# A change to a kernel

A Trainium2 kernel in Tile for eight cores. Each change is traced through the code before it is run; then its result is given, and at the end why.

## The reference

~~~python
import jax, jax.numpy as jnp
from jax import lax
import numpy as np
D_MODEL = 1024
BATCH = 1
SEQ = 1024
DEPTH = 1
D_RNN = D_MODEL
RG_HEADS = 4
RG_BLOCK = D_RNN // RG_HEADS
RG_C = 8.0
CONV4_WIDTH = 4
D_CONV = D_MODEL
CONV3_WIDTH = 3
D_FF = ((8 * D_MODEL + 3 * 256 - 1) // (3 * 256)) * 256
PLE_DIM = 256
EPS = 1e-6
IN_SPLITS = (D_RNN, D_RNN, D_CONV, D_CONV, D_CONV, D_MODEL, D_MODEL)
W_IN = sum(IN_SPLITS)
IN_OFFSETS = tuple(int(v) for v in np.cumsum(IN_SPLITS)[:-1])
kernel_name = "hybrid_rglru_shortconv_block"
def rmsnorm(x, g):
    xf = x.astype(jnp.float32)
    y = xf * lax.rsqrt(jnp.mean(xf * xf, axis=-1, keepdims=True) + EPS)
    return (y * g.astype(jnp.float32)).astype(x.dtype)
def causal_depthwise_conv(x, w):
    k_w = w.shape[0]
    t = x.shape[1]
    xp = jnp.pad(x, ((0, 0), (k_w - 1, 0), (0, 0)))
    y = xp[:, 0:t] * w[0]
    for k in range(1, k_w):
        y = y + xp[:, k:k + t] * w[k]
    return y
def block_diag_linear(x, w, b):
    bsz, t, _ = x.shape
    xh = x.reshape(bsz, t, RG_HEADS, RG_BLOCK)
    y = jnp.einsum("bthi,hij->bthj", xh, w) + b
    return y.reshape(bsz, t, RG_HEADS * RG_BLOCK)
def rg_lru(x, w_r, b_r, w_i, b_i, lam):
    r = jax.nn.sigmoid(block_diag_linear(x, w_r, b_r).astype(jnp.float32))
    i = jax.nn.sigmoid(block_diag_linear(x, w_i, b_i).astype(jnp.float32))
    log_a = -RG_C * r * jax.nn.softplus(-lam.astype(jnp.float32))
    a = jnp.exp(log_a)
    mult = jnp.sqrt(-jnp.expm1(2.0 * log_a))
    u = mult * (i * x.astype(jnp.float32))
    def step(h, au):
        a_t, u_t = au
        h = a_t * h + u_t
        return h, h
    h0 = jnp.zeros((x.shape[0], x.shape[2]), jnp.float32)
    _, hs = lax.scan(step, h0, (jnp.swapaxes(a, 0, 1), jnp.swapaxes(u, 0, 1)))
    return jnp.swapaxes(hs, 0, 1).astype(x.dtype)
def hybrid_layer(x, p_i, g_mix, w_in, conv4_w, conv4_b, w_rg_r, b_rg_r, w_rg_i, b_rg_i,
                 lru_lambda, conv3_w, w_out, g_ffn, w_gate_up, w_down, g_ple, w_ple_gate, w_ple):
    h = rmsnorm(x, g_mix)
    z = h @ w_in
    rnn_x, rnn_y, conv_b, conv_c, conv_x, gate_rnn, gate_conv = jnp.split(z, IN_OFFSETS, axis=-1)
    rnn_x = causal_depthwise_conv(rnn_x, conv4_w) + conv4_b
    y_rnn = jax.nn.gelu(rnn_y) * rg_lru(rnn_x, w_rg_r, b_rg_r, w_rg_i, b_rg_i, lru_lambda)
    y_conv = conv_b * causal_depthwise_conv(conv_c * conv_x, conv3_w)
    merged = jax.nn.sigmoid(gate_rnn) * y_rnn + jax.nn.sigmoid(gate_conv) * y_conv
    x = x + merged @ w_out
    h = rmsnorm(x, g_ffn)
    g, u = jnp.split(h @ w_gate_up, 2, axis=-1)
    x = x + (jax.nn.silu(g) * u) @ w_down
    gate = jax.nn.sigmoid(rmsnorm(x, g_ple) @ w_ple_gate)
    x = x + gate * (p_i @ w_ple)
    return x
def setup_float32(seed: int = 0) -> dict:
    key = jax.random.key(0)
    ks = jax.random.split(key, 20)
    def nrm(k, shape, fan_in):
        return jax.random.normal(k, shape, jnp.float32) * (fan_in ** -0.5)
    def gain(k, shape):
        return 1.0 + 0.05 * jax.random.normal(k, shape, jnp.float32)
    def bias(k, shape):
        return 0.02 * jax.random.normal(k, shape, jnp.float32)
    x = jax.random.normal(ks[0], (BATCH, SEQ, D_MODEL), jnp.float32)
    p = jax.random.normal(ks[1], (DEPTH, BATCH, SEQ, PLE_DIM), jnp.float32)
    g_mix = gain(ks[2], (DEPTH, D_MODEL))
    w_in = nrm(ks[3], (DEPTH, D_MODEL, W_IN), D_MODEL)
    conv4_w = nrm(ks[4], (DEPTH, CONV4_WIDTH, D_RNN), CONV4_WIDTH)
    conv4_b = bias(ks[5], (DEPTH, D_RNN))
    w_rg_r = nrm(ks[6], (DEPTH, RG_HEADS, RG_BLOCK, RG_BLOCK), RG_BLOCK)
    b_rg_r = bias(ks[7], (DEPTH, RG_HEADS, RG_BLOCK))
    w_rg_i = nrm(ks[8], (DEPTH, RG_HEADS, RG_BLOCK, RG_BLOCK), RG_BLOCK)
    b_rg_i = bias(ks[9], (DEPTH, RG_HEADS, RG_BLOCK))
    a_c = jax.random.uniform(ks[10], (DEPTH, D_RNN), jnp.float32, minval=0.9, maxval=0.999)
    a0 = a_c ** (1.0 / RG_C)
    lru_lambda = jnp.log(a0) - jnp.log1p(-a0)
    conv3_w = nrm(ks[11], (DEPTH, CONV3_WIDTH, D_CONV), CONV3_WIDTH)
    w_out = nrm(ks[12], (DEPTH, D_MODEL, D_MODEL), D_MODEL)
    g_ffn = gain(ks[13], (DEPTH, D_MODEL))
    w_gate_up = nrm(ks[14], (DEPTH, D_MODEL, 2 * D_FF), D_MODEL)
    w_down = nrm(ks[15], (DEPTH, D_FF, D_MODEL), D_FF)
    g_ple = gain(ks[16], (DEPTH, D_MODEL))
    w_ple_gate = nrm(ks[17], (DEPTH, D_MODEL, D_MODEL), D_MODEL)
    w_ple = nrm(ks[18], (DEPTH, PLE_DIM, D_MODEL), PLE_DIM)
    g_final = gain(ks[19], (D_MODEL,))
    return {"x": x, "p": p, "g_mix": g_mix, "w_in": w_in, "conv4_w": conv4_w,
            "conv4_b": conv4_b, "w_rg_r": w_rg_r, "b_rg_r": b_rg_r, "w_rg_i": w_rg_i,
            "b_rg_i": b_rg_i, "lru_lambda": lru_lambda, "conv3_w": conv3_w, "w_out": w_out,
            "g_ffn": g_ffn, "w_gate_up": w_gate_up, "w_down": w_down, "g_ple": g_ple,
            "w_ple_gate": w_ple_gate, "w_ple": w_ple, "g_final": g_final}
def reference_float32(x, p, g_mix, w_in, conv4_w, conv4_b, w_rg_r, b_rg_r, w_rg_i, b_rg_i,
              lru_lambda, conv3_w, w_out, g_ffn, w_gate_up, w_down, g_ple, w_ple_gate,
              w_ple, g_final):
    for i in range(DEPTH):
        x = hybrid_layer(x, p[i], g_mix[i], w_in[i], conv4_w[i], conv4_b[i], w_rg_r[i],
                         b_rg_r[i], w_rg_i[i], b_rg_i[i], lru_lambda[i], conv3_w[i], w_out[i],
                         g_ffn[i], w_gate_up[i], w_down[i], g_ple[i], w_ple_gate[i], w_ple[i])
    return rmsnorm(x, g_final)
_drawn_inputs = setup_float32
def setup_float32(seed=0):
    import zlib
    import numpy as np
    out = dict(_drawn_inputs(seed))
    spreads = {}
    factors = {'b_rg_r': 62.554, 'b_rg_i': 38.711, 'g_ple': 7.587}
    for name, (base, spread) in spreads.items():
        noise = np.random.default_rng([zlib.crc32(name.encode()), seed]).standard_normal(out[name].shape)
        drawn = base * np.exp(spread * noise) if base else spread * noise
        out[name] = __import__('jax').numpy.asarray(drawn.astype(out[name].dtype))
    for name, factor in factors.items():
        out[name] = (out[name] * factor).astype(out[name].dtype)
    return out
def setup_inputs():
    return {k: jnp.asarray(v).astype(jnp.bfloat16) for k, v in setup_float32(0).items()}
def reference(**inputs):
    out = reference_float32(**{k: v.astype(jnp.float32) for k, v in inputs.items()})
    return jax.tree.map(lambda v: v.astype(jnp.bfloat16), out)
~~~

## The kernel

This version passes the check below. Lines that stand in the diff are not repeated here, as marked.

~~~python
from contextlib import ExitStack
from concourse import mybir, bass
from concourse.masks import make_identity
from concourse.libnrt import PhysicalAddress, get_dma_mask_from_physical, logical_to_physical_core_id
from concourse.replica_groups import get_hbm_peer
BF = mybir.dt.bfloat16
F32 = mybir.dt.float32
ALU = mybir.AluOpType
ACT = mybir.ActivationFunctionType
ET = mybir.EngineType
EPS = 1e-6
GROUPS = [list(range(8))]
HALF = 512
TOK = 64
FFH = 1408
CHUNKS = ((0, 512), (512, 512), (1024, 384))
def input_shard_spec():
    own = ("core_a", "core_b", "hbm")
    return {
        "w_rg_r": (None, None, None, "hbm"),
        "w_rg_i": (None, None, None, "hbm"),
# ... lines 22 to 27 stand in the diff
    }
def kernel(tc, ins, outs):
# ... lines 30 to 35 stand in the diff
        wpool = es.enter_context(tc.sbuf_pool(name="wts", bufs=1))
        spool = es.enter_context(tc.sbuf_pool(name="stream", bufs=2))
        psum = es.enter_context(tc.psum_pool(name="psum", bufs=1))
        es.enter_context(tc.manual_schedule(engines={ET.PE, ET.Activation, ET.SP, ET.DVE, ET.Pool}))
        def mm_tile(name):
            return psum.tile([128, 512], F32, name=name, tag="mm", bufs=4)
        def aux_tile(name):
            return psum.tile([128, 512], F32, name=name, tag="aux", bufs=2)
        def tp_f32(name):
            return psum.tile([128, 512], F32, name=name, tag="tp", bufs=2)
        def tp_tile(name, shape):
            return psum.tile(shape, BF, name=name, tag="tp", bufs=2)
        rowsA = cpool.tile([32, 128], BF, name="rowsA")
        dve.memset(rowsA[:], 0.0)
        rowsG = cpool.tile([8, 128], BF, name="rowsG")
        rowsC = cpool.tile([16, 128], BF, name="rowsC")
        dve.memset(rowsC[:], 0.0)
        expo = cpool.tile([128, 2], F32, name="expo")
        dve.memset(expo[:], -0.5)
        mone = cpool.tile([128, 1], F32, name="mone")
        dve.memset(mone[:], -1.0)
        ident = cpool.tile([128, 128], BF, name="ident")
        make_identity(nc, ident[:])
        pairs = {}
        for kf in (1, 4):
            pairs[kf] = cpool.tile([128, 128], F32, name=f"pair{kf}")
            dve.memset(pairs[kf][:], 0.0)
            for a in range(2):
# ... lines 64 to 71 stand in the diff
        def ld(out, in_, limit=896 * 1024, after=None):
            q = sp.dma_start(out=out, in_=in_)
            ahead = 0
            for other, size in reversed(queue):
                if ahead + size > limit:
                    tc.add_manual_dep(
                        q.ins, other.ins.name,
                        mybir.DependencyInfo(mybir.DependencyClass.Sync, mybir.DependencyReason.DATA),
                        reason="bound the loads in flight")
                    break
                ahead += size
            if after is not None:
                tc.add_manual_dep(
                    q.ins, after.ins.name,
                    mybir.DependencyInfo(mybir.DependencyClass.Sync, mybir.DependencyReason.DATA),
                    reason="let a broadcast go first")
            size = 2
            for n in out.shape:
                size *= n
            queue.append((q, size))
        x_ap = ins["x"][0]
        xt = p1.tile([128, 1024], BF, name="xt")
        for s in range(2):
            ld(xt[s * TOK:(s + 1) * TOK, :], x_ap[bass.ds(pid * TOK + s * HALF, TOK), :])
        act.dma_start(out=rowsG[:], in_=ins["g_mix"][0].rearrange("(k p) -> k p", p=128))
        act.dma_start(out=rowsA[8:9, :], in_=ins["lru_lambda"][:, :])
        pool.dma_start(out=rowsA[9:13, :], in_=ins["conv4_w"][0])
        pool.dma_start(out=rowsA[13:14, :], in_=ins["conv4_b"][:, :])
        pool.dma_start(out=rowsA[14:17, :], in_=ins["conv3_w"][0])
        pool.dma_start(out=rowsA[17:18, :], in_=ins["b_rg_r"][0])
        pool.dma_start(out=rowsA[18:19, :], in_=ins["b_rg_i"][0])
        win = {}
        w_in = ins["w_in"][0].rearrange("(k p) c -> p k c", p=128)
        def load_win(name, blk, idx, after=None):
            win[name] = p1.tile([128, 8, 128], BF, name="win_" + name)
            ld(win[name][:], w_in[:, :, bass.ds(idx * 128 + blk * 1024, 128)], after=after)
        xs = []
        def load_xs(s):
            t = cpool.tile([128, 512], BF, name=f"xs{s}")
            for c in range(2):
                ld(t[c * 64:(c + 1) * 64, :],
                   x_ap[bass.ds(pid * TOK + s * HALF, TOK), c * 512:(c + 1) * 512])
            xs.append(t)
        load_win("Xw", 0, pid)
        load_win("C", 3, pid)
        xbuf = p1.tile([128, 3 + 1024], BF, name="xbuf")
        vbuf = p1.tile([128, 2 + 1024], BF, name="vbuf")
        for t, n in ((xbuf, 3), (vbuf, 2)):
            dve.memset(t[:, 0:n], 0.0)
        hzero = cpool.tile([128, 1], F32, name="hzero")
        dve.memset(hzero[:], 0.0)
        hprev = [hzero[:]]
        def ft(name):
            return p1.tile([128, 512], F32, name=name, tag="f", bufs=5)
        def bt(name):
            return p1.tile([128, 512], BF, name=name, tag="b", bufs=7)
        colsA = cpool.tile([128, 32], F32, name="colsA")
        colsC = cpool.tile([128, 16], F32, name="colsC")
        def columns(rows, cols, n):
            t = tp_tile("tpr", [128, n])
            pe.transpose(t[:], rows[:], ident[0:n, 0:n])
            dve.tensor_copy(cols[:], t[:])
        lam = colsA[:, 8:9]
        w4 = [colsA[:, 9 + i:10 + i] for i in range(4)]
        b4 = colsA[:, 13:14]
        w3 = [colsA[:, 14 + i:15 + i] for i in range(3)]
        hb = cpool.tile([128, 2], F32, name="hb")
        gcol = {"g_ffn": colsC[:, 0:8].rearrange("p (c j) -> p j c", c=2),
                "g_ple": colsC[:, 8:16].rearrange("p (c j) -> p j c", c=2)}
        lt = cpool.tile([128, 8], F32, name="lt")
        l2 = cpool.tile([128, 4], F32, name="l2")
        cc = cpool.tile([128, 2], F32, name="cc")
        def decay():
            act.activation(lt[:, 1:2], lam, ACT.Abs)
            act.activation(lt[:, 2:3], lt[:, 1:2], ACT.Exp, scale=-1.0)
            pool.tensor_scalar(lt[:, 3:4], lt[:, 2:3], 1.0, None, op0=ALU.add)
            act.activation(lt[:, 4:5], lt[:, 3:4], ACT.Ln)
            pool.tensor_scalar(lt[:, 5:6], lt[:, 3:4], -1.0, 1e-30, op0=ALU.add, op1=ALU.max)
            pool.tensor_tensor(lt[:, 6:7], lt[:, 5:6], mone[:], op=ALU.pow)
            pool.tensor_tensor(l2[:, 0:1], lt[:, 4:5], lt[:, 6:7], op=ALU.mult)
            pool.tensor_scalar(l2[:, 1:2], lt[:, 3:4], 1.0, None, op0=ALU.is_equal)
            pool.tensor_tensor(l2[:, 0:1], l2[:, 0:1], l2[:, 1:2], op=ALU.add)
            pool.tensor_tensor(l2[:, 2:3], l2[:, 0:1], lt[:, 2:3], op=ALU.mult)
            pool.tensor_scalar(l2[:, 3:4], lam, -1.0, 0.0, op0=ALU.mult, op1=ALU.max)
            pool.tensor_tensor(lt[:, 7:8], l2[:, 2:3], l2[:, 3:4], op=ALU.add)
            pool.tensor_scalar(cc[:, 0:1], lt[:, 7:8], -4.0, None, op0=ALU.mult)
            pool.tensor_scalar(cc[:, 1:2], lt[:, 7:8], 4.0, None, op0=ALU.mult)
        xT = [[p1.tile([128, 8, 4, TOK], BF, name=f"xT{h}{hf}") for hf in range(2)] for h in range(2)]
        xh = [[p1.tile([128, 4, TOK], BF, name=f"xh{h}{hf}") for hf in range(2)] for h in range(2)]
        def block(h, name, hfs=(0, 1), ps=None):
            ps = mm_tile("ps" + name) if ps is None else ps
            for hf in hfs:
                for k in range(4):
                    pe.matmul(ps[:], win[name][:, hf * 4 + k, :], xT[h][hf][:, :, k, :],
                              start=(hf == 0 and k == 0), stop=(hf == 1 and k == 3))
            return ps
        def conv4(h):
            lo = h * 512
            b = xbuf
            a0 = ft("cva")
            dve.tensor_scalar(a0[:], b[:, lo:lo + 512], w4[0], b4, op0=ALU.mult, op1=ALU.add)
            for j in range(1, 4):
                a1 = ft("cvb") if j < 3 else p1.tile([128, 512], BF, name="xc", tag="xc", bufs=2)
                dve.scalar_tensor_tensor(a1[:], b[:, lo + j:lo + j + 512], w4[j], a0[:], op0=ALU.mult, op1=ALU.add)
                a0 = a1
            return a0
        def entered(buffers, stream, sems=1):
# ... lines 179 to 184 stand in the diff
            act.activation(scrap[:], hzero[:], func)
        def half(h, hook):
            lo = h * 512
            if h == 0:
                cx, co, rem, xco = first
            else:
                xco = p1.tile([128, 512], BF, name="xco", tag="xco", bufs=2)
                cx, co, (rem,) = entered([xco[:]], f"x{h}")
            if h == 0:
                ps, psC = block(h, "Xw", (0,)), block(h, "C", (0,))
                block(h, "Xw", (1,), ps)
            else:
                ps = block(h, "Xw")
# ... lines 198 to 208 stand in the diff
            cx.__exit__(None, None, None)
            hook("Xw")
            psC = block(h, "C") if h else block(h, "C", (1,), psC)
            cC = bt("cC")
            act.copy(cC[:], psC[:])
            hook("C")
            psX = block(h, "X3")
            dve.tensor_tensor(vbuf[:, 2 + lo:2 + lo + 512], cC[:], psX[:], op=ALU.mult)
            s0 = p1.tile([128, 512], F32, name="s0", tag="s0", bufs=1)
            pool.tensor_scalar(s0[:], vbuf[:, lo:lo + 512], w3[0], None, op0=ALU.mult)
            s1 = p1.tile([128, 512], F32, name="s1", tag="s1", bufs=1)
            pool.tensor_scalar(s1[:], vbuf[:, lo + 1:lo + 513], w3[1], None, op0=ALU.mult)
            s2 = p1.tile([128, 512], F32, name="s2", tag="s2", bufs=1)
            pool.tensor_scalar(s2[:], vbuf[:, lo + 2:lo + 514], w3[2], None, op0=ALU.mult)
            pool.tensor_tensor(s2[:], s2[:], s1[:], op=ALU.add)
# ... lines 224 to 230 stand in the diff
            hook("Y")
            preload(ACT.Exp)
            if h == 0:
                psB = block(h, "B")
            pg = []
            for gi in range(2):
                pr_ = aux_tile("rg")
                pe.matmul(pr_[:], wrg[:, gi, 0, :], xcw[:], start=True, stop=False)
                pg.append(pr_)
            for gi in range(2):
                pe.matmul(pg[gi][:], wrg[:, gi, 1, :], xco[:], start=False, stop=True)
            if h == 1:
                psB = block(h, "B")
            tr = ft("tr")
            act.activation(tr[:], pg[0][:], ACT.Tanh, bias=hb[:, 0:1], scale=0.5)
            a = p1.tile([128, 512], F32, name="a", tag="a", bufs=1)
            act.activation(a[:], tr[:], ACT.Exp, bias=cc[:, 0:1], scale=cc[:, 0:1])
            th = ft("th")
# ... lines 249 to 255 stand in the diff
            dve.scalar_tensor_tensor(m2[:], a2[:], 1.0, th[:], op0=ALU.add, op1=ALU.mult)
            mu = ft("mu")
            act.activation(mu[:], m2[:], ACT.Sqrt, scale=0.25)
            preload(ACT.Gelu_apprx_tanh)
            wi = ft("wi")
            dve.scalar_tensor_tensor(wi[:], ti[:], 1.0, xcw[:], op0=ALU.add, op1=ALU.mult)
            yc = bt("yc")
            dve.tensor_tensor(yc[:], s2[:], psB[:], op=ALU.mult)
            u = ft("u")
            dve.tensor_tensor(u[:], wi[:], mu[:], op=ALU.mult)
            hs = p1.tile([128, 512], F32, name="hs", tag="hs", bufs=1)
            dve.tensor_tensor_scan(hs[:], a[:], u[:], hprev[0], op0=ALU.mult, op1=ALU.add)
            if h == 0:
                hprev[0] = cpool.tile([128, 1], F32, name="hlast")[:]
                dve.tensor_copy(hprev[0], hs[:, 511:512])
            psR = block(h, "GR")
            tR = bt("tR")
            act.activation(tR[:], psR[:], ACT.Tanh, scale=0.5)
            hook("GR")
            psG = block(h, "GC")
            tG = bt("tG")
# ... lines 277 to 282 stand in the diff
            dve.scalar_tensor_tensor(e1[:], tR[:], 1.0, gh[:], op0=ALU.add, op1=ALU.mult)
            e2 = bt("e2")
            dve.scalar_tensor_tensor(e2[:], tG[:], 1.0, yc[:], op0=ALU.add, op1=ALU.mult)
            m = p1.tile([128, 512], BF, name="m", tag="m", bufs=2)
            dve.tensor_tensor(m[:], e1[:], e2[:], op=ALU.add)
            n = co.remote_dma_broadcast_einops(mT[:], m[:], remote_sem=rem,
                                               rearrange="R p (S t) -> S p R t", sizes=dict(S=8))
            co.wait_inc(rem, n, acquire=[mT[:]])
            cx.__exit__(None, None, None)
            mTs[h] = mT
        x1 = [spool.tile([128, 512], F32, name=f"x1_{s}", bufs=1) for s in range(2)]
# ... lines 294 to 315 stand in the diff
            for i, j in enumerate(js):
                pe.transpose(tp[:, i, :, :], src[:, j * 128:(j + 1) * 128], ident[:])
# ... lines 318 to 327 stand in the diff
                pe.matmul(ps[0:64, :ln], lhsT, ra, start=(i == 0), stop=(i == n - 1))
                pe.matmul(ps[64:128, :ln], lhsT, rb, start=(i == 0), stop=(i == n - 1))
        sums = {}
        def w_out_stage(s):
            ps = mm_tile("pso")
# ... lines 333 to 356 stand in the diff
            gu_mm(s, ci, 0)
# ... lines 358 to 387 stand in the diff
            act.activation(pps[s][:], ps[:], ACT.Copy, scale=0.5)
        def ple_q(s, sl):
            pool.tensor_tensor(x1[s][:, sl], x1[s][:, sl], pps[s][:, sl], op=ALU.add)
        psz = {}
        PIECES = (slice(0, 320), slice(320, 512))
        def ple_mm(s, f):
            psz[s, f] = mm_tile("psz")
            sl = PIECES[f]
            for k in range(8):
                for c in range(2):
                    pe.matmul(psz[s, f][c * 64:(c + 1) * 64, 0:sl.stop - sl.start], hTs[s][:, k % 4, k // 4, :],
                              wpg[:, k, c * 512 + sl.start:c * 512 + sl.stop], start=(k == 0), stop=(k == 7))
        fin = {0: [], 1: []}
        def ple_act(s, f):
            sl = PIECES[f]
            act.activation(tgs[s][:, sl], psz[s, f][:, 0:sl.stop - sl.start], ACT.Tanh, scale=r_[s])
        def ple_dve(s, f):
            sl = PIECES[f]
            tg = tgs[s][:, sl]
            dve.tensor_tensor(tg, tg, pps[s][:, sl], op=ALU.mult)
            dve.tensor_tensor(x1[s][:, sl], tg, x1[s][:, sl], op=ALU.add)
            sq = spool.tile([128, 512], BF, name="sqs", tag="sqs", bufs=1)
            st = late.tile([128, 1], F32, name=f"st{s}{f}")
# ... lines 411 to 417 stand in the diff
                    logical_to_physical_core_id(arm.logical - rank, node), node_id=node)
                co.remote_dma(ev[:, rank, :], obs[s][:], remote_sem=sems[rank // 4], pid=root.pnc,
                              routing_id=root.rid,
                              dma_engine_mask=get_dma_mask_from_physical(arm.pa.phys, root.phys))
                if rank:
                    for sem, n in ((sems[0], 4), (sems[1], 2)):
                        for i in range(n):
                            co.remote_sem_update(sem, pid=arm.pa.pnc, routing_id=arm.pa.rid, dma_engine_mask=0xFFFF)
# ... lines 426 to 432 stand in the diff
                    for g in range(2):
                        for c in range(2):
                            sp.dma_start(out=o_v[s, c][:, g * 4:(g + 1) * 4, :],
                                         in_=ev[c * 64:(c + 1) * 64, g * 4:(g + 1) * 4, :])
        warm = tp_tile("warm", [128, 128])
        preload(ACT.Exp)
        for i in range(52):
            pe.transpose(warm[:], ident[:], ident[:])
        xco0 = p1.tile([128, 512], BF, name="xco", tag="xco", bufs=2)
        cx0, co0, sems0 = entered([xco0[:]] + [xT[h][hf][:] for h in range(2) for hf in range(2)], "x0", sems=5)
        ms = p1.tile([128, 2], F32, name="ms")
        me = p1.tile([128, 1], F32, name="me0")
        rs = p1.tile([128, 1], F32, name="rs0")
        xn = p1.tile([128, 1024], BF, name="xn")
        act.activation(xn[:, 0:512], xt[:, 0:512], ACT.Square, scale=1.0 / 32, accum_out=ms[:, 0:1])
        dve.scalar_tensor_tensor(xn[:, 512:1024], xt[:, 512:1024], 1.0 / 1024, xt[:, 512:1024],
                                 op0=ALU.mult, op1=ALU.mult, accum_out=ms[:, 1:2])
        dve.scalar_tensor_tensor(me[:], ms[:, 0:1], EPS, ms[:, 1:2], op0=ALU.add, op1=ALU.add)
        pool.tensor_tensor(rs[:], me[:], expo[:, 0:1], op=ALU.pow)
        colsG = cpool.tile([128, 8], F32, name="colsG")
        colt = aux_tile("colt")[:].bitcast(BF)[:, 0:8]
        pe.transpose(colt, rowsG[:], ident[0:8, 0:8])
        dve.tensor_copy(colsG[:], colt)
        for i in range(6):
            pe.transpose(warm[:], ident[:], ident[:])
        tps = []
        for hf in range(2):
            cs = slice(hf * 512, (hf + 1) * 512)
            dve.tensor_scalar(xn[:, cs], xt[:, cs], rs[:], None, op0=ALU.mult)
            tps.append(psum.tile([128, 4, 2, TOK], BF, name="tpx", tag="mm", bufs=4))
            for kk in range(4):
                pe.transpose(tps[hf][:, kk, :, :], xn[:, cs.start + kk * 128:cs.start + (kk + 1) * 128], ident[:])
        share_n = {}
        def share_ev(h, hf):
            return dve.tensor_tensor(xh[h][hf][:], tps[hf][:, :, h, :],
                                     colsG[:, hf * 4:hf * 4 + 4].unsqueeze(2).to_broadcast([128, 4, TOK]), op=ALU.mult)
        def share_send(h, hf):
            share_n[h, hf] = co0.remote_dma_broadcast_einops(
                xT[h][hf][:].rearrange("p r k t -> p r (k t)"), xh[h][hf][:].rearrange("p k t -> p (k t)"),
                remote_sem=sems0[1 + h * 2 + hf], repeat="R p f -> S p R f")
        gate = share_ev(0, 0)
        share_send(0, 0)
        share_ev(0, 1)
        share_send(0, 1)
        columns(rowsA, colsA, 32)
        dve.tensor_scalar(hb[:], colsA[:, 17:19], 0.5, None, op0=ALU.mult)
        for i in range(66):
            pe.transpose(warm[:], ident[:], ident[:])
        load_win("X3", 4, pid, after=gate)
        load_win("Y", 1, pid)
        load_win("B", 2, pid)
        wrg = p1.tile([128, 2, 2, 128], BF, name="wrg")
        for gi, nm in enumerate(("w_rg_r", "w_rg_i")):
            flat = ins[nm][0].rearrange("h i j -> (h i) j")
            ld(wrg[:, gi, 0, :], flat[bass.ds(pid * 128, 128), :])
            ld(wrg[:, gi, 1, :], flat[bass.ds(oth * 128, 128), :])
        load_win("GR", 5, pid)
        load_win("GC", 6, pid)
        load_xs(0)
        load_xs(1)
        w_out_v = ins["w_out"][0].rearrange("(k p) c -> p k c", p=128)
        for q in range(8):
            ld(wout[:, q, :], w_out_v[:, q, :])
        pr = cpool.tile([128, 256], BF, name="pr")
        for s in range(2):
# ... lines 498 to 507 stand in the diff
        for hf in range(2):
            share_ev(1, hf)
            co0.wait_inc(sems0[1 + hf], share_n[0, hf], acquire=[xT[0][hf][:]])
        for hf in range(2):
            share_send(1, hf)
        decay()
# ... lines 514 to 598 stand in the diff
        sl = PIECES[0]
        pool.tensor_tensor(x1[1][:, sl], x1[1][:, sl], gfin[:, sl], op=ALU.mult)
        ple_mm(1, 1)
        ple_act(1, 1)
# ... lines 603 to 609 stand in the diff
        out_store(0)
        out_store(1)
~~~

## The check

Each version is built for the chip and then run in the instruction-level simulator with its race detector on. The run must end, and the outputs must be finite and agree with the reference within bounds. A version can fail by a data race, a semaphore race, a deadlock, NaN or inf, wrong values, a read of memory that it has not written, or a refusal by the build. The simulator fills memory that was never written with NaN and refuses most reads of bytes that still belong to an earlier tile. Tile gives a tile its slot at its first write; tiles of one tag take their slots in the order in which the code first writes them, while other ready work may be reordered; a deadlock over slots is found when the kernel is built.

## Change 1, to the kernel above

~~~diff
--- before.py
+++ after.py
@@ -22,6 +22,7 @@
         "b_rg_r": (None, ("core_a", "core_b"), "hbm"),
         "b_rg_i": (None, ("core_a", "core_b"), "hbm"),
         "lru_lambda": (None, own),
+        "w_down": (None, "hbm", None),
         "conv3_w": (None, None, own),
         "conv4_w": (None, None, own),
         "conv4_b": (None, own),
@@ -30,6 +31,7 @@
     nc = tc.nc
     pe, act, dve, pool, sp = nc.tensor, nc.scalar, nc.vector, nc.gpsimd, nc.sync
     pid = sp.partition_id()
+    par = pid % 2
     oth = (pid // 2) * 2 + (pid + 1) % 2
     with ExitStack() as es:
         cpool = es.enter_context(tc.sbuf_pool(name="const", bufs=1))
@@ -64,8 +66,16 @@
                 for b in range(2):
                     dve.tensor_scalar(pairs[kf][a * 64:(a + 1) * 64, b * 64:(b + 1) * 64],
                                       ident[a * 64:(a + 1) * 64, a * 64:(a + 1) * 64], kf / 1024, None, op0=ALU.mult)
+        sel = []
+        for a in range(2):
+            sel.append(cpool.tile([128, 128], F32, name=f"sel{a}"))
+            dve.memset(sel[a][:], 0.0)
+            dve.tensor_copy(sel[a][:, a * 64:(a + 1) * 64], pairs[1][:, 0:64])
         wout = wpool.tile([128, 8, 1024], BF, name="wout")
-        wgu = wpool.tile([128, 8, 5632], BF, name="wgu")
+        wgu = wpool.tile([128, 8, 2 * FFH], BF, name="wgu")
+        wd = wpool.tile([128, 11, 1024], BF, name="wd")
+        wpg = wpool.tile([128, 8, 1024], BF, name="wpg")
+        wpl = wpool.tile([128, 2, 1024], BF, name="wpl")
         ppool = es.enter_context(ExitStack())
         p1 = ppool.enter_context(tc.sbuf_pool(name="p1", bufs=1))
         queue = []
@@ -179,6 +189,13 @@
             c = tc.collective(replica_groups=GROUPS, shared_outs=buffers, sems=sems, stream=stream)
             co = c.__enter__()
             return c, co, co.sems
+        def pair_send(co, out, in_, sem):
+            for arm in tc.SwitchCoreId([ET.Pool], n=128):
+                peer = get_hbm_peer(arm.pa)
+                co.remote_dma(out, in_, remote_sem=sem, pid=peer.peer_pid, routing_id=peer.peer_routing_id,
+                              dma_engine_mask=peer.peer_dma_mask)
+            co.wait_inc(sem, 16, acquire=[out])
+        hx = [cpool.tile([128, 2, 514], BF, name=f"hx{s}") for s in range(2)]
         mTs = {}
         scrap = cpool.tile([128, 1], F32, name="scrap")
         def preload(func):
@@ -198,11 +215,7 @@
             act.copy(xbuf[:, 3 + lo:3 + lo + 512], ps[:])
             xcw = conv4(h)
             hook("Xw0")
-            for arm in tc.SwitchCoreId([ET.Pool], n=128):
-                peer = get_hbm_peer(arm.pa)
-                co.remote_dma(xco[:], xcw[:], remote_sem=rem, pid=peer.peer_pid, routing_id=peer.peer_routing_id,
-                              dma_engine_mask=peer.peer_dma_mask)
-            co.wait_inc(rem, 16, acquire=[xco[:]])
+            pair_send(co, xco[:], xcw[:], rem)
             if h == 0:
                 for hf in range(2):
                     co.wait_inc(sems0[3 + hf], share_n[1, hf], acquire=[xT[1][hf][:]])
@@ -224,7 +237,8 @@
             pool.tensor_tensor(s2[:], s2[:], s0[:], op=ALU.add)
             hook("X3")
             mT = spool.tile([128, 8, TOK], BF, name="mT")
-            cx, co, (rem,) = entered([mT[:]], f"a{h}")
+            cx, co, sems = entered([mT[:]] + [hx[0][:, 1, :]] * h, f"a{h}", sems=1 + h)
+            rem = sems[0]
             psY = block(h, "Y")
             G = bt("G")
             act.activation(G[:], psY[:], ACT.Gelu_apprx_tanh)
@@ -249,7 +263,7 @@
             act.activation(th[:], tr[:], ACT.Tanh, bias=cc[:, 1:2], scale=cc[:, 1:2])
             ti = bt("ti")
             act.activation(ti[:], pg[1][:], ACT.Tanh, bias=hb[:, 1:2], scale=0.5)
-            hook("rg")
+            hook("rg", co, sems)
             a2 = ft("a2")
             dve.tensor_tensor(a2[:], a[:], a[:], op=ALU.mult)
             m2 = ft("m2")
@@ -277,6 +291,7 @@
             act.activation(tG[:], psG[:], ACT.Tanh, scale=0.5)
             if h == 1:
                 preload(ACT.Silu)
+            hook("GC")
             gh = bt("gh")
             dve.tensor_tensor(gh[:], G[:], hs[:], op=ALU.mult)
             e1 = bt("e1")
@@ -294,22 +309,22 @@
         xb = [spool.tile([128, 512], BF, name=f"xb_{s}", bufs=1) for s in range(2)]
         r_ = {}
         hTs, aTs = {}, {}
-        def stats_a(src, name):
+        def stats_a(src, out):
             sq = spool.tile([128, 512], BF, name="sqs", tag="sqs", bufs=1)
-            ss = cpool.tile([128, 1], F32, name=name)
-            act.activation(sq[:], src[:], ACT.Square, accum_out=ss[:])
-            return ss
-        def stats_b(parts, name, psum_tile=None):
-            n = len(parts)
-            me = cpool.tile([128, n], F32, name=name + "m")
-            r = cpool.tile([128, n], F32, name=name)
-            for i, (ss, k) in enumerate(parts):
-                pm = (psum_tile or aux_tile)("pm")
-                for j, t in enumerate(ss):
-                    pe.matmul(pm[:, 0:1], pairs[k][:], t, start=(j == 0), stop=(j == len(ss) - 1))
-                dve.tensor_scalar(me[:, i:i + 1], pm[:, 0:1], k * EPS, None, op0=ALU.add)
-            pool.tensor_tensor(r[:], me[:], expo[:, 0:n], op=ALU.pow)
-            return [r[:, i:i + 1] for i in range(n)]
+            act.activation(sq[:], src[:], ACT.Square, accum_out=out)
+        def stats_b(terms, k, name):
+            me = cpool.tile([128, 1], F32, name=name + "m")
+            r = cpool.tile([128, 1], F32, name=name)
+            pm = tp_f32("pm")
+            for j, (mat, t) in enumerate(terms):
+                pe.matmul(pm[:, 0:1], mat[:], t, start=(j == 0), stop=(j == len(terms) - 1))
+            dve.tensor_scalar(me[:], pm[:, 0:1], k * EPS, None, op0=ALU.add)
+            pool.tensor_tensor(r[:], me[:], expo[:, 0:1], op=ALU.pow)
+            return r[:]
+        def rstd(terms, k, name):
+            return stats_b([(pairs[k], t) for t in terms], k, name)
+        def rstd_pair(s):
+            return stats_b([(sel[a], hx[s][:, a, 512:514].bitcast(F32)) for a in range(2)], 1, f"rx{s}")
         def transposed(out, src, gains, js):
             n = len(js)
             tp = tp_tile("tph", [128, n, 2, TOK])
@@ -318,10 +333,12 @@
             sl = slice(js[0], js[0] + n)
             dve.tensor_tensor(out[:, sl, :, :], tp[:],
                               gains[:, sl, :].unsqueeze(3).to_broadcast([128, n, 2, TOK]), op=ALU.mult)
-        def hidden_T(s, g, js=(0, 1, 2, 3)):
-            if js[0] == 0:
-                hTs[s] = spool.tile([128, 4, 2, TOK], BF, name="hT", tag="hT", bufs=2)
-            transposed(hTs[s][:], xb[s], gcol[g], js)
+        def hidden_T(s):
+            transposed(hx[s][:, 0, 0:512].rearrange("p (j c t) -> p j c t", j=4, c=2), xb[s], gcol["g_ffn"],
+                       (0, 1, 2, 3))
+        def hidden_T2(s):
+            hTs[s] = spool.tile([128, 4, 2, TOK], BF, name="hT", tag="hT", bufs=2)
+            transposed(hTs[s][:], xb[s], gcol["g_ple"], (0, 1, 2, 3))
         def colmm(ps, k_pairs, ln=512):
             n = len(k_pairs)
             for i, (lhsT, ra, rb) in enumerate(k_pairs):
@@ -333,24 +350,23 @@
             colmm(ps, [(mTs[s][:, k, :], wout[:, k, 0:512], wout[:, k, 512:1024]) for k in range(8)])
             dve.scalar_tensor_tensor(xb[s][:], ps[:], 0.5, xs[s][:], op0=ALU.mult, op1=ALU.add)
             dve.scalar_tensor_tensor(x1[s][:], ps[:], 0.5, xs[s][:], op0=ALU.mult, op1=ALU.add)
-            sums[s] = stats_a(x1[s], f"ss{s}")
+            stats_a(x1[s], hx[s][:, 0, 512:514].bitcast(F32))
         pss = {}
         def gu_mm(s, ci, up, lo=0, hi=8):
             off, ln = CHUNKS[ci]
-            hT = hTs[s]
-            base = 2 * FFH * up + off
+            base = FFH * up + off
             if lo == 0:
                 pss[s, ci, up] = mm_tile("gu")
-            ps = pss[s, ci, up]
             for k in range(lo, hi):
-                for c in range(2):
-                    w0 = base + c * FFH
-                    pe.matmul(ps[c * 64:(c + 1) * 64, :ln], hT[:, k % 4, k // 4, :], wgu[:, k, w0:w0 + ln],
-                              start=(k == 0), stop=(k == 7))
+                o = (k % 4 * 2 + k // 4) * TOK
+                for a in range(2):
+                    pe.matmul(pss[s, ci, up][a * 64:(a + 1) * 64, :ln], hx[s][:, a, o:o + TOK],
+                              wgu[:, k, base:base + ln], start=(k == 0), stop=(k == 7))
         def gu_act(s, ci):
             ln = CHUNKS[ci][1]
-            sl = sls[ci % 2]
+            sl = late.tile([128, 512], BF, name="sl", tag="sl", bufs=2)
             act.activation(sl[:, :ln], pss[s, ci, 0][:, :ln], ACT.Silu, scale=r_[s])
+            avs[s, ci] = late.tile([128, 512], BF, name="av", tag="av", bufs=3)
             dve.scalar_tensor_tensor(avs[s, ci][:, :ln], pss[s, ci, 1][:, :ln], r_[s], sl[:, :ln],
                                      op0=ALU.mult, op1=ALU.mult)
         def gu_chunk(s, ci):
@@ -358,30 +374,31 @@
             gu_mm(s, ci, 1)
             gu_act(s, ci)
         def act_T(s, ci):
-            av = avs[s, ci]
             off, ln = CHUNKS[ci]
             nb = ln // 128
-            tp = tp_tile("tpa", [128, 4, 2, TOK])
+            tp = tp_tile("tpa", [128, 4, 128])
             for j in range(nb):
-                pe.transpose(tp[:, j, :, :], av[:, j * 128:(j + 1) * 128], ident[:])
+                pe.transpose(tp[:, j, :], avs[s, ci][:, j * 128:(j + 1) * 128], ident[:])
             j0 = off // 128
-            dve.tensor_copy(aTs[s][:, j0:j0 + nb, :, :], tp[:, 0:nb, :, :])
+            dve.tensor_copy(aTs[s][:, j0:j0 + nb, :], tp[:, 0:nb, :])
         psd = {}
-        def down(s, lo, hi, f0=0, fn=512):
-            if lo == 0:
-                psd[s] = aux_tile("psd")
-            for kk in range(lo, hi):
+        def down(s, slot):
+            ps = psd[s, slot] = aux_tile("psd")
+            for j in range(11):
                 for c in range(2):
-                    pe.matmul(psd[s][c * 64:(c + 1) * 64, 0:fn], aTs[s][:, kk % 11, kk // 11, :],
-                              wd[:, kk, c * 512 + f0:c * 512 + f0 + fn], start=(kk == 0), stop=(kk == 21))
-            if hi == 22:
-                sl = slice(f0, f0 + fn)
-                dve.tensor_tensor(xb[s][:, sl], psd[s][:, 0:fn], x1[s][:, sl], op=ALU.add)
-                dve.tensor_tensor(x1[s][:, sl], psd[s][:, 0:fn], x1[s][:, sl], op=ALU.add)
-                sq = spool.tile([128, 512], BF, name="sqs", tag="sqs", bufs=1)
-                st = late.tile([128, 1], F32, name=f"sd{s}{f0}")
-                act.activation(sq[:, 0:fn], x1[s][:, sl], ACT.Square, accum_out=st[:])
-                sums.setdefault((s, "d"), []).append(st[:])
+                    pe.matmul(ps[c * 64:(c + 1) * 64, :], aTs[s][:, j, slot * TOK:(slot + 1) * TOK],
+                              wd[:, j, c * 512:(c + 1) * 512], start=(j == 0), stop=(j == 10 and slot == 1))
+        def down_send(s):
+            act.copy(ys[s][:], psd[s, 1][:])
+            pair_send(co, yr[s][:], ys[s][:], sems[5 + s])
+        def down_add(s):
+            for c in range(2):
+                pe.matmul(psd[s, 0][c * 64:(c + 1) * 64, :], ident[:, c * 64:(c + 1) * 64], yr[s][:],
+                          start=False, stop=True)
+            dve.tensor_tensor(xb[s][:], psd[s, 0][:], x1[s][:], op=ALU.add)
+            dve.tensor_tensor(x1[s][:], psd[s, 0][:], x1[s][:], op=ALU.add)
+            sums[s] = late.tile([128, 1], F32, name=f"sd{s}")
+            stats_a(x1[s], sums[s][:])
         def ple_p(s):
             ps = mm_tile("psp")
             colmm(ps, [(pT[:, k, s, :], wpl[:, k, 0:512], wpl[:, k, 512:1024]) for k in range(2)])
@@ -411,7 +428,7 @@
             act.activation(sq[:, sl], x1[s][:, sl], ACT.Square, accum_out=st[:])
             fin[s].append(st[:])
         def out_send(s, co, sems):
-            ev = wout[:, :, s * 512:(s + 1) * 512]
+            ev = every[:, :, s * 512:(s + 1) * 512]
             for arm in tc.SwitchCoreId([ET.Pool], n=512):
                 node, rank = arm.node_id_4, arm.logical % 8
                 root = PhysicalAddress.from_phys(
@@ -426,7 +443,7 @@
             for g, n in ((0, 64), (1, 32)):
                 co.wait_inc(sems[g], n, acquire=[ev[:, g * 4:(g + 1) * 4, :]])
         def out_store(s):
-            ev = wout[:, :, s * 512:(s + 1) * 512]
+            ev = every[:, :, s * 512:(s + 1) * 512]
             o_v = outs[0][0].rearrange("(s r t) (c f) -> s c t r f", s=2, r=8, c=2)
             for arm in tc.SwitchCoreId([ET.SP], n=512):
                 if arm.logical % 8 == 0:
@@ -498,10 +515,18 @@
             ld(pr[s * 64:(s + 1) * 64, :], ins["p"][0, 0][bass.ds(pid * TOK + s * HALF, TOK), :])
         wgu_v = ins["w_gate_up"][0].rearrange("(k p) c -> p k c", p=128)
         for off, ln in CHUNKS:
-            for base in (0, FFH, 2 * FFH, 3 * FFH):
+            for up in range(2):
                 for kh in range(4):
                     sl = slice(kh * 2, kh * 2 + 2)
-                    ld(wgu[:, sl, base + off:base + off + ln], wgu_v[:, sl, base + off:base + off + ln])
+                    ld(wgu[:, sl, up * FFH + off:up * FFH + off + ln],
+                       wgu_v[:, sl, bass.ds(par * FFH + (up * 2 * FFH + off), ln)])
+        wd_v = ins["w_down"][0].rearrange("(k p) c -> p k c", p=128)
+        for q in range(11):
+            ld(wd[:, q, :], wd_v[:, q, :])
+        ld(wpl[:], ins["w_ple"][0].rearrange("(k p) c -> p k c", p=128))
+        wpg_v = ins["w_ple_gate"][0].rearrange("(k p) c -> p k c", p=128)
+        for q in range(8):
+            ld(wpg[:, q, :], wpg_v[:, q, :])
         gfin = cpool.tile([128, 512], BF, name="gfin")
         for c in range(2):
             ld(gfin[c * 64:(c + 1) * 64, :], ins["g_final"][c * 512:(c + 1) * 512].partition_broadcast(64))
@@ -514,85 +539,81 @@
         pool.dma_start(out=rowsC[0:8, :], in_=ins["g_ffn"][0].rearrange("(k p) -> k p", p=128))
         pool.dma_start(out=rowsC[8:16, :], in_=ins["g_ple"][0].rearrange("(k p) -> k p", p=128))
         first = (cx0, co0, sems0[0], xco0)
-        def hook0(at):
+        def hook0(at, *_):
             pass
-        def hook1(at):
+        def hook1(at, co=None, sems=None):
             if at == "C":
                 columns(rowsC, colsC, 16)
             elif at == "Y":
                 w_out_stage(0)
             elif at == "rg":
-                hidden_T(0, "g_ffn")
-                (r_[0],) = stats_b([([sums[0][:]], 1)], "r0", tp_f32)
+                hidden_T(0)
+                pair_send(co, hx[0][:, 1, :], hx[0][:, 0, :], sems[1])
+            elif at == "GC":
+                r_[0] = rstd_pair(0)
         half(0, hook0)
         half(1, hook1)
         ppool.close()
         late = es.enter_context(tc.sbuf_pool(name="late", bufs=1, reuse_waits="tile"))
-        sls = [late.tile([128, 512], BF, name=f"sl{i}") for i in range(2)]
         avs = {}
-        for s in range(2):
-            for ci in range(3 - s):
-                avs[s, ci] = late.tile([128, CHUNKS[ci][1]], BF, name=f"av{s}{ci}")
-            aTs[s] = late.tile([128, 11, 2, TOK], BF, name=f"aT{s}")
-        avs[1, 2] = avs[0, 0]
-        wd = late.tile([128, 22, 1024], BF, name="wd")
-        wpg = late.tile([128, 8, 1024], BF, name="wpg")
-        wpl = late.tile([128, 2, 1024], BF, name="wpl")
+        aTs = [late.tile([128, 11, 128], BF, name=f"aT{s}") for s in range(2)]
+        ys = [late.tile([128, 512], BF, name=f"ys{s}") for s in range(2)]
+        yr = [late.tile([128, 512], BF, name=f"yr{s}") for s in range(2)]
+        every = late.tile([128, 8, 1024], BF, name="every")
         pT = late.tile([128, 2, 2, TOK], BF, name="pT")
         tgs = [late.tile([128, 512], F32, name="tg")] * 2
         pps = [late.tile([128, 512], F32, name=f"pp{s}") for s in range(2)]
         obs = [late.tile([128, 512], BF, name=f"ob{s}") for s in range(2)]
-        wd_v = ins["w_down"][0].rearrange("(k p) c -> p k c", p=128)
-        for q in range(22):
-            ld(wd[:, q, :], wd_v[:, q, :])
-        ld(wpl[:], ins["w_ple"][0].rearrange("(k p) c -> p k c", p=128))
-        wpg_v = ins["w_ple_gate"][0].rearrange("(k p) c -> p k c", p=128)
-        for q in range(8):
-            ld(wpg[:, q, :], wpg_v[:, q, :])
+        cx, co, sems = entered([every[:], hx[1][:, 1, :], yr[0][:], yr[1][:]], "o", sems=7)
         gu_chunk(0, 0)
-        gu_mm(0, 1, 0)
+        gu_chunk(0, 1)
         w_out_stage(1)
-        gu_mm(0, 1, 1, 0, 4)
-        hidden_T(1, "g_ffn")
-        gu_mm(0, 1, 1, 4, 8)
-        gu_act(0, 1)
         act_T(0, 0)
-        (r_[1],) = stats_b([([sums[1][:]], 1)], "r1")
-        cx, co, sems = entered([wout[:]], "o", sems=4)
-        gu_chunk(1, 0)
+        gu_mm(0, 2, 0)
+        gu_mm(0, 2, 1, 0, 4)
+        hidden_T(1)
+        pair_send(co, hx[1][:, 1, :], hx[1][:, 0, :], sems[4])
+        gu_mm(0, 2, 1, 4, 8)
+        gu_act(0, 2)
         act_T(0, 1)
-        gu_chunk(1, 1)
-        act_T(1, 0)
-        gu_chunk(0, 2)
-        act_T(1, 1)
-        gu_chunk(1, 2)
-        act_T(0, 2)
-        down(0, 0, 22)
-        act_T(1, 2)
         tpp = tp_tile("tpp", [128, 2, 2, TOK])
         for k in range(2):
             pe.transpose(tpp[:, k, :, :], pr[:, k * 128:(k + 1) * 128], ident[:])
         dve.tensor_copy(pT[:], tpp[:])
         ALL = slice(0, 512)
-        down(1, 0, 8)
-        hidden_T(0, "g_ple")
-        (r_[0],) = stats_b([(sums[0, "d"], 4)], "h0", tp_f32)
+        act_T(0, 2)
+        down(0, 1)
+        down_send(0)
+        down(0, 0)
+        r_[1] = rstd_pair(1)
+        gu_chunk(1, 0)
+        down_add(0)
+        gu_chunk(1, 1)
+        act_T(1, 0)
+        hidden_T2(0)
+        r_[0] = rstd([sums[0][:]], 4, "h0")
         ple_p(0)
+        ple_q(0, ALL)
+        gu_chunk(1, 2)
+        act_T(1, 1)
         ple_p(1)
-        ple_q(0, ALL)
-        down(1, 8, 22)
+        act_T(1, 2)
+        down(1, 1)
+        down_send(1)
+        down(1, 0)
         ple_mm(0, 0)
         ple_act(0, 0)
-        hidden_T(1, "g_ple")
-        (r_[1],) = stats_b([(sums[1, "d"], 4)], "h1", tp_f32)
-        ple_q(1, ALL)
         ple_dve(0, 0)
+        down_add(1)
         ple_mm(0, 1)
         ple_act(0, 1)
+        hidden_T2(1)
+        r_[1] = rstd([sums[1][:]], 4, "h1")
+        ple_q(1, ALL)
         ple_dve(0, 1)
         ple_mm(1, 0)
         ple_act(1, 0)
-        (rf0,) = stats_b([(fin[0], 1)], "rf0", tp_f32)
+        rf0 = rstd(fin[0], 1, "rf0")
         dve.scalar_tensor_tensor(obs[0][:], x1[0][:], rf0, gfin[:], op0=ALU.mult, op1=ALU.mult)
         out_send(0, co, sems[0:2])
         ple_dve(1, 0)
@@ -603,7 +624,7 @@
         ple_dve(1, 1)
         sl = PIECES[1]
         pool.tensor_tensor(x1[1][:, sl], x1[1][:, sl], gfin[:, sl], op=ALU.mult)
-        (rf1,) = stats_b([(fin[1], 1)], "rf1", tp_f32)
+        rf1 = rstd(fin[1], 1, "rf1")
         dve.tensor_scalar(obs[1][:], x1[1][:], rf1, None, op0=ALU.mult)
         out_send(1, co, sems[2:4])
         cx.__exit__(None, None, None)
~~~

### Trace

1. Hunks in order.
 - Spec: `"w_down": (None, "hbm", None)`.
 - `par = pid % 2`.
 - Consts `sel0/1`; `wgu` halves to `2 * FFH`; `wd` (11 blocks), `wpg`, `wpl` move into `wts`.
 - `pair_send` is factored out; new `hx[s]` is [128,2,514] BF.
 - The half's inline send becomes `pair_send`.
 - Collective `a{h}` gains `hx[0][:, 1, :]` and a second semaphore when h=1.
 - `hook("rg", co, sems)` and `hook("GC")`.
 - `stats_a/stats_b` rewritten; sums go into `hx`, `pm` always on tag `tp`.
 - `hidden_T` fills `hx`; `hidden_T2` fills `hTs`.
 - `gu_mm`, `gu_act`, `act_T`, `down`, `down_send`, `down_add` work on 128 tokens of a pair and half of the FFN.
 - Output gathers into `every`.
 - Loads and the final schedule are reordered; collective `"o"` has 7 semaphores.

2. Does each core hold matching halves? `w_rg_r` is sharded `"hbm"` on its last dim, 256 to 128 columns, so one axis of size 2. Then `w_down` has 1408 rows = 11*128, and `wd_v[:, q, :]` for q=0..10 fits. The `wgu` source starts at `par * FFH + up * 2 * FFH + off`: par=1, up=1, off=1024 gives 1408+2816+1024=5248, ending 5632, the full width. The parity of `wd` follows the existing pairing, in which `wrg` rows `pid*128` meet the core's own 128 output columns. Gate, up and down halves agree.

3. Space. `wts`: 16384+45056+22528+16384+4096=104448, against 106496 before. Const gains `hx` 2*2056 and `sel` 2*512, 5136. The net growth is about 3 KiB. The visible p1 tiles sum to about 76 KB, const about 11 KB, stream about 11 KB: about 203 KB against the about 208 KiB that the Trainium skill's SBUF page gives as usable. That is near 10 KB of slack. `late` is about 40 KB in place of p1, so it fits.

4. Layout of `hx`. `hidden_T` writes columns 0:512 as (j c t). `gu_mm` reads `o = (k % 4 * 2 + k // 4) * TOK`: k=0 gives 0; k=5 gives j=1, c=1, o=192; k=7 gives j=3, c=1, o=448, ending 512. That matches feature chunk k = c*4+j. The sum sits at 512:514, byte 1024 in slot 0 and 1028+1024=2052 in slot 1, both multiples of 4, so the F32 view is aligned. All 514 elements of slot 0 are written: by the transposes' evacuation and by `accum_out` in `w_out_stage`, both before `pair_send` reads them.

5. Are the norms right for peer tokens? `pairs[1][p,q]` is 1/1024 where p%64 == q%64. `sel[a]` puts its first 64 columns at a*64 with zeros elsewhere, written after the loop that completes `pairs`. Two matmuls, start at a=0 and stop at a=1, give rows 0-63 the own means and rows 64-127 the peer's. `gu_mm` places slot a at partitions a*64, so `r_[s]` lines up per partition.

6. Exchange of `hx[0]`. `entered` names slot 1 as a shared output before hook "Y". At "rg", `hidden_T(0)` then `pair_send` runs: send, then `co.wait_inc(sem, 16, acquire=[out])`. The semaphore is `sems[1]`, while the broadcast uses `rem = sems[0]`. One peer adds 16 once, so no other increment can meet the wait. `rstd_pair(0)` at "GC" and `gu_chunk(0, 0)` come after the acquire. `hook0` accepts `*_`, and `hook1` has defaults for the calls with one argument.

7. Collective `"o"`: semaphores 0-3 go to `out_send`, 4 to `hx[1]`, 5 and 6 to `yr`. Each pair semaphore is used once. `yr` and `every` are shared outputs entered before any send. Does any core read unwritten `every`? The SP store is under `arm.logical % 8 == 0`, and that core receives `ev[:, rank, :]` from all ranks and acquires both groups of four.

8. Could Pool waits form a cycle? Pool order: send `hx[1]`, wait; send `ys[0]`, wait; pow of `rx1`. The peer's `ys[0]` needs `down(0, 1)`, hence `gu_chunk(0, *)` with `r_[0]` from the earlier half, not `rx1`. `down_add(0)` follows `gu_chunk(1, 0)` on PE, whose operands need only `hx[1]`; the ACT and DVE parts need `rx1`, produced after Pool's wait on data already sent. Every core runs the same order and each send precedes its wait, so no cycle appears.

9. Down accumulation. `down(s, 1)` opens and stops its bank; `down(s, 0)` starts at j=0 and stays open. c=0 writes quadrants 0-1 and c=1 quadrants 2-3, so each start clears only its own half, per the Trainium skill's PSUM page. Nothing else starts in that `aux` bank before `down_add`. There `ident[:, c*64:(c+1)*64]` picks rows c*64+t of `yr`, and start=False adds to set bits. Slot 1's partial is the peer's tokens, so the received block is for own tokens in the same (c, f) layout. Correct.

10. Slots. `aux` has 2: psd(0,1), psd(0,0), psd(1,1), psd(1,0). The third needs the ACT copy of the first, and the fourth needs `down_add(0)`; both are earlier in the code. `av` has 3: (1,0) reuses (0,0) after `act_T(0, 0)`, and (1,2) reuses (0,2) after `act_T(0, 2)`. `sl` has 2, each consumed in its own `gu_act`. `mm` has 4: `pso` for s=1 is fifth in that stretch and waits for gate (0,0), read by `gu_act(0, 0)` before it. `tp` has 2, and every `pm` or transpose tile on it but `warm` is evacuated at once. No slot waits on a later reader.

11. Partial chunks and transposes. Chunk 2 has ln=384, nb=3, `j0=8`, filling `aTs` blocks 8..10; chunks 0 and 1 fill 0..7. `down` reads 0..10. The third block run copies `tp[:, 0:nb, :]` only, so nothing unwritten is read.

12. Overwrites of `x1`, `xb`, `r_`. `down_add` reads `x1` into `xb` and then into itself, `stats_a` reads it, and `ple_q` adds after. `hidden_T2` follows `down_add`. `r_[0]` is rebound to h0 after the last `gu_act(0, 2)`, `r_[1]` to h1 after `gu_act(1, 2)`. The shared `tg` is overwritten by `ple_act(1, 0)` only after `ple_dve(0, 0)`. `down_add` has one PSUM input per DVE instruction; the ACT copy and the bf16 matmul operands are legal.

13. Weighing. No fault was met. The riskiest new access is the peer's remote write into `hx[s][:, 1, :]`, a slice of a tile whose other slot is written locally at the same time. It is closed by the shared-output entry and `co.wait_inc(sem, 16, acquire=[out])`. The builder's handling of such slices as shared outputs is a small residual doubt. The version is expected to run to the end with correct values.

Verdict before the run: it passes the check (chance of passing: 84 in 100).

### Result

The version produced NaN or inf.

~~~text
concourse.bass_interp.WorkerFailure: Worker process crashed during simulation: 2 (exit code 1), 3 (exit code 1), 7 (exit code 1)
Worker 2 raised bass_rust.NonfiniteError: hx0_184 has 1 nan elements, 0.0015199416342412452%
(The other workers' errors are in this exception's `raised`, and on stderr.)
~~~

## Trying a fix

Worker 2 reports one NaN in `hx0_184`, 0.0015199416%: 1 in 65792 = 128*514, exactly one slot of `hx[0]` counted as BF elements. Workers 3 and 7 also stopped; their messages are not shown. `stats_a` writes an fp32 sum through `[:, 0, 512:514].bitcast(F32)`, then the new `pair_send(co, hx[0][:, 1, :], hx[0][:, 0, :], sems[1])` reads all 514 as bfloat16. Element 512 is the low 16 bits of the sum, arbitrary mantissa bits; with bits 7 to 14 set it likely reads as NaN although the sum is finite. The copied slot must have a dtype under which every element is a number. Declaring `hx` F32 does that: each word's high half is a finite bfloat16 or the sum's own. Local bf16 uses take views. `hx[1]` shares the slip and the cure.

~~~diff
--- before.py
+++ after.py
@@ -196,5 +196,5 @@
                               dma_engine_mask=peer.peer_dma_mask)
             co.wait_inc(sem, 16, acquire=[out])
-        hx = [cpool.tile([128, 2, 514], BF, name=f"hx{s}") for s in range(2)]
+        hx = [cpool.tile([128, 2, 257], F32, name=f"hx{s}") for s in range(2)]
         mTs = {}
         scrap = cpool.tile([128, 1], F32, name="scrap")
@@ -325,5 +325,5 @@
             return stats_b([(pairs[k], t) for t in terms], k, name)
         def rstd_pair(s):
-            return stats_b([(sel[a], hx[s][:, a, 512:514].bitcast(F32)) for a in range(2)], 1, f"rx{s}")
+            return stats_b([(sel[a], hx[s][:, a, 256:257]) for a in range(2)], 1, f"rx{s}")
         def transposed(out, src, gains, js):
             n = len(js)
@@ -335,5 +335,5 @@
                               gains[:, sl, :].unsqueeze(3).to_broadcast([128, n, 2, TOK]), op=ALU.mult)
         def hidden_T(s):
-            transposed(hx[s][:, 0, 0:512].rearrange("p (j c t) -> p j c t", j=4, c=2), xb[s], gcol["g_ffn"],
+            transposed(hx[s][:, 0, 0:256].bitcast(BF).rearrange("p (j c t) -> p j c t", j=4, c=2), xb[s], gcol["g_ffn"],
                        (0, 1, 2, 3))
         def hidden_T2(s):
@@ -351,5 +351,5 @@
             dve.scalar_tensor_tensor(xb[s][:], ps[:], 0.5, xs[s][:], op0=ALU.mult, op1=ALU.add)
             dve.scalar_tensor_tensor(x1[s][:], ps[:], 0.5, xs[s][:], op0=ALU.mult, op1=ALU.add)
-            stats_a(x1[s], hx[s][:, 0, 512:514].bitcast(F32))
+            stats_a(x1[s], hx[s][:, 0, 256:257])
         pss = {}
         def gu_mm(s, ci, up, lo=0, hi=8):
@@ -361,5 +361,5 @@
                 o = (k % 4 * 2 + k // 4) * TOK
                 for a in range(2):
-                    pe.matmul(pss[s, ci, up][a * 64:(a + 1) * 64, :ln], hx[s][:, a, o:o + TOK],
+                    pe.matmul(pss[s, ci, up][a * 64:(a + 1) * 64, :ln], hx[s][:, a, o // 2:(o + TOK) // 2].bitcast(BF),
                               wgu[:, k, base:base + ln], start=(k == 0), stop=(k == 7))
         def gu_act(s, ci):
~~~

Both exchanges now copy 257 fp32 words per partition, still 1028 bytes, and no word has the low half of the sum as its exponent. The tile stays 2056 bytes, so space is unchanged. Every `o` is a multiple of 64, so halving is exact, and the bf16 views cover the same bytes. The new risk is a narrowing `bitcast` of a sliced SBUF tile; `colt` already does one on PSUM. A later exchange could still hide another fault. Chance of passing: 85 in 100.

The patched version passed the check.

The run confirms that with `hx` as F32 both exchanges and the later reads pass the check; it tests neither exchange alone, and the patched version was not run on a chip. The same bytes move to the same places, so the patch quiets the check and gives up no overlap.

## Why change 1 failed

The rule that decides the case comes from the message: the simulator tests data for nonfinite values under the dtype that the access declares, not the one under which the value was stored. Read as bf16, the low 16 bits of an fp32 sum are a NaN about once in 258, if those bits are taken as random.

Before the change no fp32 value was sent: the sums stood in F32 tiles of their own, and the moves carried tiles written as bf16.

On a chip only the checker objects: source and destination are both bf16, so by the Trainium skill's DMA page nothing is cast, and the sum is used only through `.bitcast(F32)`.

The trace in hindsight. Step 4 fell short. It tested alignment ("both multiples of 4") and that "All 514 elements of slot 0 are written", and stopped, without asking under which dtype the send reads them. The tile's `BF`, the `.bitcast(F32)` in `w_out_stage` and the uncast slice `hx[0][:, 0, :]` in the send show that dtype before any run; with 128 sums for `hx[0]` on each of eight cores a NaN pattern is nearly sure, if the low bits are taken as random.

Step 13 named the right transfer, but doubted only the slice as a shared output.

Step 8 speaks of "Pool's wait" and lists the waits in Pool's order, which is false: by default `wait_inc` holds no engine and makes this core's later uses of the acquired buffers wait. The conclusion of no cycle stands the more easily, and the patched version leaves the order of these sends as it was.

To carry over. Where a change packs an fp32 value into a bf16 tile so that one transfer carries both, check each access that reads the packed bytes under the narrow dtype: half of an fp32 can be a NaN pattern there, and the simulator's nonfinite test objects.
